# A change to a kernel

A Trainium2 kernel in Tile for eight cores. Each change is traced through the code before it is run; then its result is given, and at the end why.

## The inputs

From the reference program:

~~~python
D_MODEL = 1024
BATCH = 1
SEQ = 2048
DEPTH = 1
D_MIX = D_MODEL
D_HYENA = D_MIX // 2
D_POOL = D_MIX - D_HYENA
HYENA_ORDER = 2
SHORT_CONV = 3
FILTER_EMB = 33
FILTER_HIDDEN = 64
FILTER_INNER = 2
DECAY_TARGET = 1e-2
FAST_DECAY_PCT = 0.3
SLOW_DECAY_PCT = 1.5
POOL_WINDOWS = (2, 4, 8, 16)
N_POOL_GROUPS = len(POOL_WINDOWS)
POOL_GROUP = D_POOL // N_POOL_GROUPS
D_HY_STREAMS = (HYENA_ORDER + 1) * D_HYENA
D_IN_PROJ = D_HY_STREAMS + D_HYENA + 2 * D_POOL
DEEPNORM_ALPHA = (2.0 * DEPTH) ** 0.25
DEEPNORM_BETA = (8.0 * DEPTH) ** -0.25
LN_EPS = 1e-5
kernel_name = "hybrid_hyena_pool_adaln_deepnorm_encoder"
_drawn_inputs = setup_float32
def setup_float32(seed: int = 0) -> dict:
    key = jax.random.key(0)
    ks = jax.random.split(key, 21)
    f32 = jnp.float32
    def nrm(k, shape, scale):
        return jax.random.normal(k, shape, f32) * scale
    n = DEPTH
    return {
        "x": nrm(ks[0], (BATCH, SEQ, D_MODEL), 1.0),
        "c": nrm(ks[1], (BATCH, D_MODEL), 1.0),
        "w_ada": nrm(ks[2], (n, D_MODEL, 3 * D_MODEL), 0.5 * D_MODEL ** -0.5),
        "b_ada": nrm(ks[3], (n, 3 * D_MODEL), 0.02),
        "w_in": nrm(ks[4], (n, D_MODEL, D_IN_PROJ), D_MODEL ** -0.5),
        "b_in": nrm(ks[5], (n, D_IN_PROJ), 0.02),
        "conv_w": nrm(ks[6], (n, SHORT_CONV, D_HY_STREAMS), SHORT_CONV ** -0.5),
        "conv_b": nrm(ks[7], (n, D_HY_STREAMS), 0.02),
        "filt_w1": nrm(ks[8], (n, FILTER_EMB, FILTER_HIDDEN), FILTER_EMB ** -0.5),
        "filt_b1": nrm(ks[9], (n, FILTER_HIDDEN), 0.1),
        "filt_w_inner": nrm(ks[10], (n, FILTER_INNER, FILTER_HIDDEN, FILTER_HIDDEN), FILTER_HIDDEN ** -0.5),
        "filt_b_inner": nrm(ks[11], (n, FILTER_INNER, FILTER_HIDDEN), 0.1),
        "filt_w_out": nrm(ks[12], (n, FILTER_HIDDEN, HYENA_ORDER * 2 * D_HYENA),
                          FILTER_HIDDEN ** -0.5 * (SEQ / 8.0) ** -0.5),
        "filt_freq": 1.0 + nrm(ks[13], (n, FILTER_HIDDEN), 0.1),
        "hyena_bias": nrm(ks[14], (n, HYENA_ORDER, D_HYENA), 1.0),
        "pool_w": nrm(ks[15], (n, N_POOL_GROUPS, POOL_GROUP, POOL_GROUP), POOL_GROUP ** -0.5),
        "pool_scale": 1.0 + nrm(ks[16], (n, D_POOL), 0.1),
        "w_out": nrm(ks[17], (n, D_MIX, D_MODEL), D_MIX ** -0.5 * DEEPNORM_BETA),
        "b_out": nrm(ks[18], (n, D_MODEL), 0.02),
        "ln_g": 1.0 + nrm(ks[19], (n, D_MODEL), 0.05),
        "ln_b": nrm(ks[20], (n, D_MODEL), 0.02),
    }
def setup_float32(seed=0):
    import zlib
    import numpy as np
    out = dict(_drawn_inputs(seed))
    spreads = {}
    factors = {'b_in': 3.832, 'pool_scale': 8.0, 'b_out': 8.0, 'ln_b': 2.95}
    for name, (base, spread) in spreads.items():
        noise = np.random.default_rng([zlib.crc32(name.encode()), seed]).standard_normal(out[name].shape)
        drawn = base * np.exp(spread * noise) if base else spread * noise
        out[name] = jnp.asarray(drawn.astype(out[name].dtype))
    for name, factor in factors.items():
        out[name] = (out[name] * factor).astype(out[name].dtype)
    return out
def setup_inputs():
    return {k: jnp.asarray(v).astype(jnp.bfloat16) for k, v in setup_float32(0).items()}
~~~

## The kernel

This version passes the check below. Parts that the changes do not touch are left out, as marked.

~~~python
import math
from contextlib import ExitStack
import ml_dtypes
import numpy as np
import concourse.bass as bass
import concourse.tile as tile
from concourse import mybir
from concourse.libnrt import PhysicalAddress, get_dma_mask_from_physical, logical_to_physical_core_id
BF = mybir.dt.bfloat16
F32 = mybir.dt.float32
ACT = mybir.ActivationFunctionType
ALU = mybir.AluOpType
GROUPS = [list(range(8))]
L = 2048
N = 4096
MAGIC = 12582912.0
TWO_PI_DOWN = 6.283185
ALPHA = 2.0 ** 0.25
WINDOWS = (2, 4, 8, 16)
def input_shard_spec():
    cores = ("core_a", "core_b", "hbm")
    return {
        "w_ada": (None, None, cores),
        "b_ada": (None, cores),
        "hyena_bias": (None, None, cores),
        "pool_scale": (None, cores),
        "pool_w": (None, ("core_a", "core_b"), None, "hbm"),
    }
def _bf(a):
    return np.ascontiguousarray(np.asarray(a, dtype=np.float64).astype(np.float32).astype(ml_dtypes.bfloat16))
# ... lines 31 to 39 left out
    lo, hi = math.log(1e-2) / 1.5, math.log(1e-2) / 0.3
# ... lines 41 to 50 left out
    k1 = np.arange(32)
# ... lines 52 to 73 left out
    c_, s_ = np.cos(phi), np.sin(phi)
# ... lines 75 to 92 left out
        def block(ti, to, width):
            src = np.arange(128 * ti, 128 * ti + 128)[:, None]
            dst = to + np.arange(width)[None, :]
            m = ((src >= lo_[dst]) & (src < hi_[dst])) / (hi_[dst] - lo_[dst]).astype(np.float64)
            return m - (src == dst)
# ... lines 98 to 102 left out
_C = _constants()
def kernel(tc, ins, outs):
    nc = tc.nc
    out = outs[0]
    ins = {k: v[tuple(slice(None) for _ in v.shape)] for k, v in ins.items()}
    cst = {k: nc.inline_tensor(v, name="c_" + k) for k, v in _C.items()}
    x = ins["x"]
    w_in = ins["w_in"]
    ET = mybir.EngineType
    with ExitStack() as es:
        pool = es.enter_context(tc.sbuf_pool(name="sb", bufs=1))
        pool2 = es.enter_context(tc.sbuf_pool(name="sb2", bufs=2))
        psA = es.enter_context(tc.psum_pool(name="psA", bufs=4))
        psB = es.enter_context(tc.psum_pool(name="psB", bufs=4))
        es.enter_context(tc.manual_schedule(engines={ET.SP, ET.Pool, ET.Activation, ET.PE, ET.DVE}))
        def ps(p=psA, dtype=F32):
            if dtype == BF:
                return p.tile([128, 1024], BF, tag="ps", name="psb")
            return p.tile([128, 512], F32, tag="ps", name="psf")
        def sb(shape, name, dtype=BF, tag=None):
            return pool.tile(shape, dtype, name=name, tag=tag or name)
        PADL = 2
        mats = sb([128, 1024], "mats")
        ID = mats[:, 0:128]
        FA = mats[:, 128:256]
        FU = mats[:, 256:512]
        AI = mats[:, 512:768]
# ... lines 130 to 142 left out
        wsb = sb([128, 8, 384], "wsb")
        wsm = sb([128, 8, 384], "wsm", tag="wz")
        wpin = sb([128, 8, 128], "wpin")
        pw = sb([128, 64], "pw")
        vrows = sb([6, 6, 64], "vrows")
        band = sb([128, 640], "band")
        hE = sb([128, 64, 64], "hE", tag="hEkre")
        wv = w_in[0].rearrange("(k p) (s q) -> p k s q", p=128, q=512)
        wfv = ins["filt_w_out"][0].rearrange("p (o r c) -> p o r c", o=2, r=2)
        def xtile(n):
            return xst[:, n, :]
        def load_x(n):
            for h in range(2):
                nc.sync.dma_start(out=xtile(n)[:, 512 * h:512 * h + 512], in_=x[0, 128 * n:128 * n + 128, 512 * h:512 * h + 512])
# ... lines 157 to 186 left out
        for s_ in (0, 1):
# ... lines 188 to 200 left out
        pB = sb([64, 2052], "pB")
        q1A = sb([128, 2048], "q1A", tag="qA")
        q1B = sb([64, 2048], "q1B")
        sB = sb([64, 2048], "sB")
        for t_ in (pA, pB):
            nc.vector.memset(t_[:, 0:PADL], 0.0)
            nc.vector.memset(t_[:, PADL + 2048:PADL + 2050], 0.0)
        drA = nc.dram_tensor("drA", [2, 32, 4096], BF)
        zz = sb([128, 2, 1024], "zz", tag="zz")
        U = pool.tile([128, 8, 1024], BF, tag="bigA", name="U")
        Ug = pool.tile([128, 2, 8, 512], BF, tag="bigB", name="Ug")
        junk = sb([1, 2], "junk")
        uown = sb([128, 2, 8, 64], "uown", tag="yp")
        def xt_mm(n):
            px = ps(psA, BF)
            for k in range(8):
                nc.tensor.transpose(px[:, 128 * k:128 * k + 128], xtile(n)[:, 128 * k:128 * k + 128], ID)
            return px
        def xt_ev(n, px, act=False):
            d = U[:, :, 128 * n:128 * n + 128]
            s_ = px[:].rearrange("p (k t) -> p k t", k=8)
            if act:
                nc.scalar.copy(d, s_)
            else:
                nc.vector.tensor_copy(d, s_)
        def xt(n, act=False):
            xt_ev(n, xt_mm(n), act)
# ... lines 228 to 251 left out
        vecs = [sb([128, 6], f"vec{m}", F32) for m in range(3)]
        mod = modT[:].rearrange("p r f -> p (r f)")
        sc1 = sb([128, 8], "sc1", F32)
        shb = sb([128, 8], "shb")
        gateb = sb([128, 8], "gateb")
        q1b = [sb([128, 1], f"q1b{m}", F32) for m in range(2)]
        pbias = [sb([128, 1], f"pbias{m}", F32) for m in range(3)]
        def prep_scale(m, ks):
            for k in ks:
                nc.vector.tensor_scalar(out=wsm[:, k, 128 * m:128 * m + 128], in0=wsb[:, k, 128 * m:128 * m + 128],
                                        scalar1=sc1[:, k:k + 1], scalar2=None, op0=ALU.mult)
        def prep_bias(m):
            lo = 64 if m == 2 else 0
            pb = ps(psB)
            for k in range(8):
                nc.tensor.matmul(pb[lo:128, 0:1], lhsT=wsb[:, k, 128 * m + lo:128 * m + 128], rhs=shb[:, k:k + 1], start=(k == 0), stop=(k == 7))
            nc.vector.tensor_add(pbias[m][lo:128, :], pb[lo:128, 0:1], vecs[m][lo:128, 0:1])
            if m < 2:
                nc.vector.scalar_tensor_tensor(out=q1b[m][:], in0=pbias[m][:], scalar=vecs[m][:, 2:3], in1=vecs[m][:, 4:5], op0=ALU.mult, op1=ALU.add)
        def project(m, i, pj, ks):
            for k in ks:
                nc.tensor.matmul(pj[:], lhsT=wsm[:, k, 128 * m:128 * m + 128], rhs=U[:, k, 512 * i:512 * i + 512] if i < 2 else Ug[:, i - 2, :, 64 * k:64 * k + 64], start=(k == 0), stop=(k == 7))
        CUTS = (0, 510, 1022, 1534, 2048)
        def conv_ops(m, np_, p, q1, dst, i):
            v = vecs[m]
            lo, hi = CUTS[i], CUTS[i + 1]
            n = hi - lo
            sl = slice(512 * i, 512 * i + 512)
            ops = []
            if m:
                ops.append(lambda: nc.vector.tensor_scalar(out=q1[0:np_, sl], in0=p[0:np_, PADL + 512 * i:PADL + 512 * i + 512], scalar1=v[0:np_, 2:3],
                                                           scalar2=v[0:np_, 4:5], op0=ALU.mult, op1=ALU.add))
            t_ = {}
            def first():
                t_[0], t_[1] = (pool2.tile([128, 514], BF, name="cq%d" % q) for q in range(2))
                nc.vector.tensor_scalar(out=t_[0][0:np_, 0:n], in0=p[0:np_, PADL + lo - 1:PADL + hi - 1], scalar1=v[0:np_, 1:2], scalar2=None, op0=ALU.mult)
            ops.append(first)
            ops.append(lambda: nc.vector.tensor_scalar(out=t_[1][0:np_, 0:n], in0=p[0:np_, PADL + lo + 1:PADL + hi + 1], scalar1=v[0:np_, 3:4], scalar2=None, op0=ALU.mult))
            ops.append(lambda: nc.vector.tensor_add(t_[0][0:np_, 0:n], q1[0:np_, lo:hi], t_[0][0:np_, 0:n]))
            ops.append(lambda: nc.vector.tensor_add(dst[0:np_, lo:hi], t_[0][0:np_, 0:n], t_[1][0:np_, 0:n]))
            return ops
        def proj_vx(i):
            pj = ps(psA)
            project(0, i, pj, range(8))
            nc.scalar.activation(out=pA[:, PADL + 512 * i:PADL + 512 * i + 512], in_=pj[:], func=ACT.Identity, bias=pbias[0][:])
            if i < 3:
                nc.scalar.activation(out=q1A[:, 512 * i:512 * i + 512], in_=pj[:], func=ACT.Identity, scale=vecs[0][:, 2:3], bias=q1b[0][:])
            else:
                nc.vector.tensor_scalar(out=q1A[:, 512 * i:512 * i + 512], in0=pj[:], scalar1=vecs[0][:, 2:3], scalar2=q1b[0][:], op0=ALU.mult, op1=ALU.add)
        def conv_vx(i):
            for f in conv_ops(0, 128, pA, q1A, sA, i):
                f()
            if i:
                eng = nc.sync if i == 3 else nc.gpsimd
                lo, hi = (0, 512) if i == 1 else ((512, 1024) if i == 2 else (1024, 2048))
                for h in range(2):
                    eng.dma_start(
                        out=drA[h, lo // 64:hi // 64, :].rearrange("a (c b) -> c a b", b=64),
                        in_=sA[64 * h:64 * h + 64, lo:hi].rearrange("p (a b) -> p a b", b=64))
        kk = sb([128, 64, 64], "kk", tag="kkkim")
        wfog = wfo[:].rearrange("p o (g c) -> p c o g", c=2)
        def taps_mm(bb):
            pk = ps(psB)
            for b8 in range(8):
                b = 8 * bb + b8
                for c2 in range(2):
                    nc.tensor.matmul(pk[64 * c2:64 * c2 + 64, 64 * b8:64 * b8 + 64], lhsT=hE[:, b, :],
                                     rhs=wfog[:, c2, :, :], start=True, stop=True)
            return pk
        def taps_mul(bb, pk):
            nc.vector.tensor_mul(
                kk[:, :, 8 * bb:8 * bb + 8].rearrange("p (o g) b -> p b o g", o=2),
                pk[:].rearrange("p (b o g) -> p b o g", b=8, o=2),
                dec[:, 8 * bb:8 * bb + 8, :].unsqueeze(2).to_broadcast([128, 8, 2, 32]))
            if bb == 0:
                for c2 in range(2):
                    p0 = 64 * c2
                    nc.vector.tensor_add(
                        kk[p0:p0 + 1, :, 0], kk[p0:p0 + 1, :, 0],
                        hbias[p0:p0 + 1, :, :].rearrange("p o (g c) -> p c (o g)", c=2)[:, c2, :])
        gbc = sb([128, 1024], "gbc")
        def gate_rows(h):
            pgb = ps(psB)
            for i in range(4):
                k = 4 * h + i
                nc.tensor.matmul(pgb[:, 128 * i:128 * i + 128], lhsT=gateb[:, k:k + 1].to_broadcast([128, 128]), rhs=ID, start=True, stop=True)
            nc.scalar.copy(gbc[:, 512 * h:512 * h + 512], pgb[:])
        hprev = [None]
        def mlp_mm(layer):
            pp = ps(psB)
            if layer == 0:
                for h in range(2):
                    nc.tensor.matmul(pp[64 * h:64 * h + 64, 0:128], lhsT=w1[:], rhs=zt[:, 128 * h:128 * h + 128], start=True, stop=True)
            else:
                nc.tensor.matmul(pp[:, 0:128], lhsT=wi[:, layer - 1, :], rhs=hprev[0][:], start=True, stop=True)
            y = pool2.tile([128, 128], F32, name="mlpy")
            nc.scalar.activation(out=y[:], in_=pp[:, 0:128], func=ACT.Identity, scale=fs[:], bias=fb[:, layer:layer + 1])
            return y
        def mlp_sin(layer, y):
            r = pool2.tile([128, 128], F32, name="mlpr")
            nc.vector.tensor_scalar(out=r[:], in0=y[:], scalar1=MAGIC, scalar2=MAGIC, op0=ALU.add, op1=ALU.subtract)
            nc.vector.tensor_sub(r[:], y[:], r[:])
            if layer < 2:
                hprev[0] = pool2.tile([128, 128], BF, name="mlph")
                nc.scalar.activation(out=hprev[0][:], in_=r[:], func=ACT.Sin, scale=TWO_PI_DOWN)
            else:
                for h in range(2):
                    nc.scalar.activation(out=hsend[:].rearrange("p (b a) -> p b a", a=4)[:, :, 2 * h:2 * h + 2],
                                         in_=r[64 * h:64 * h + 64, :].rearrange("p (b a) -> p b a", a=2), func=ACT.Sin, scale=TWO_PI_DOWN)
# ... lines 361 to 372 left out
        hv = hrecv[:].rearrange("p r (b i) -> p r b i", i=4)
        bfm = sb([128, 32, 128], "bfm")
        bim = sb([128, 32, 128], "bim")
        xres = sb([128, 2, 1024], "xres")
        lng = sb([128, 1024], "lng")
        lnb = sb([128, 1024], "lnb")
        bob = sb([128, 1024], "bob")
# ... lines 380 to 406 left out
        xt(2)
        xt(3, True)
        pv = ps(psB, BF)
        for m in range(3):
            nc.tensor.transpose(pv[:, 8 * m:8 * m + 6], vrows[:, 2 * m:2 * m + 2, :].rearrange("r s q -> r (s q)"), ID[0:6, 0:6])
        for m in range(3):
            nc.vector.tensor_copy(vecs[m][:], pv[:, 8 * m:8 * m + 6])
        prep_bias(0)
        xt(4)
        xt(5, True)
        proj_vx(0)
        xt(6)
        xt(7)
        conv_vx(0)
        nc.vector.tensor_copy(hE[0:64, :, 0:32].rearrange("p b (r i) -> p r b i", i=4), hv)
        nc.vector.tensor_copy(hE[64:128, ::-1, ::-1][:, :, 0:32].rearrange("p b (r i) -> p r b i", i=4), hv)
        proj_vx(1)
        nc.vector.tensor_copy(gateb[:], mod[:, 16:24])
        wo = sb([128, 8, 1024], "wo")
        conv_vx(1)
        pks = [taps_mm(bb) for bb in range(3)]
        proj_vx(2)
        taps_mul(0, pks[0])
        taps_mul(1, pks[1])
        conv_vx(2)
        taps_mul(2, pks[2])
        pks = [taps_mm(bb) for bb in range(3, 6)]
        taps_mul(3, pks[0])
        proj_vx(3)
        taps_mul(4, pks[1])
        conv_vx(3)
        nc.gpsimd.tensor_mul(wsm[:, :, 128:256], wsb[:, :, 128:256], sc1[:].unsqueeze(2).to_broadcast([128, 8, 128]))
        taps_mul(5, pks[2])
        for bb in range(6, 8):
            taps_mul(bb, taps_mm(bb))
        gate_rows(0)
        gate_rows(1)
        for h in range(2):
            nc.sync.dma_start(out=zz[:, h, :], in_=drA[h, :, :].rearrange("a (c f) -> (a c) f", c=4))
        nc.sync.dma_start(out=bim[:, 16:32, :], in_=biv[:, 16:32, :])
        nc.sync.dma_start(out=wo[:, 4:8, :], in_=ins["w_out"][0, 512:1024, :].rearrange("(k p) n -> p k n", p=128))
        nc.sync.dma_start(out=wpin[:], in_=wv[:, :, 4, bass.ds((pid // 2) * 128, 128)])
        nc.sync.dma_start(out=pw[:], in_=ins["pool_w"].rearrange("o g c d -> (o g c) d"))
        nc.sync.dma_start(out=wsb[:, :, 320:384], in_=wv[:, :, 5, bass.ds(pid * 64, 64)])
        nc.sync.dma_start(out=wo[:, 0:4, :], in_=ins["w_out"][0, 0:512, :].rearrange("(k p) n -> p k n", p=128))
        nc.sync.dma_start(out=band[:], in_=cst["band"][bass.ds(pid // 2, 1), :, :].rearrange("o p f -> (o p) f"))
        nc.sync.dma_start(out=bob[:], in_=ins["b_out"].to_broadcast([128, 1024]))
        nc.sync.dma_start(out=xres[:], in_=x[0].rearrange("(j s p) d -> s p j d", j=2, s=8)[bass.ds(pid, 1), :, :, :].rearrange("s p j d -> (s p) j d"))
        for t_, nm in ((lng, "ln_g"), (lnb, "ln_b")):
            nc.sync.dma_start(out=t_[:], in_=ins[nm].to_broadcast([128, 1024]))
        gaf = sb([128, 32, 128], "gaf", tag="gafxr")
        kre = sb([128, 2, 32, 64], "kre", tag="hEkre")
        kim = sb([128, 2, 32, 64], "kim", tag="kkkim2")
        late = []
        pend = [0]
        def post(n):
            while n > 0 and late:
                late.pop(0)()
                n -= 1
        def sync():
            post(len(late))
        def psw(dtype=F32):
            while pend[0] >= 3:
                post(1)
            pend[0] += 1
            return ps(psB, dtype)
        def done():
            pend[0] -= 1
        def evac(*fns):
            late.extend(fns[:-1])
            def last():
                fns[-1]()
                done()
            late.append(last)
        def cp(eng, d, s_):
            if eng == 0:
                return lambda: nc.vector.tensor_copy(d, s_)
            return lambda: nc.scalar.copy(d, s_)
        def spectrum_a(o):
            for q in range(4 * o, 4 * o + 4):
                pg = psw()
                for i in range(8):
                    og = 8 * q + i
                    for ri in range(2):
                        nc.tensor.matmul(pg[64 * ri:64 * ri + 64, 64 * i:64 * i + 64], lhsT=kk[:, og, :],
                                         rhs=FA[:, 64 * ri:64 * ri + 64], start=True, stop=True)
                evac(cp(q % 2, gaf[:, :, 16 * q:16 * q + 16].rearrange("p k c -> p c k"), pg[:].rearrange("p (c k) -> p c k", k=32)))
                yield 0.45
        def spectrum_b(o):
            sync()
            for q in range(4):
                pr = psw()
                for i in range(8):
                    k1 = 8 * q + i
                    nc.tensor.matmul(pr[:, 64 * i:64 * i + 64], lhsT=bfm[:, k1, :], rhs=gaf[:, k1, 64 * o:64 * o + 64], start=True, stop=True)
                kq = slice(8 * q, 8 * q + 8)
                prv = pr[:].rearrange("p (k c) -> p k c", c=64)
                evac(cp(0, kre[0:64, o, kq, :], prv[0:64]), cp(1, kim[64:128, o, kq, :], prv[64:128]))
                if q % 2:
                    k2q = slice(8 * q - 8, 8 * q + 8)
                    late.append(lambda k2q=k2q: (nc.vector if o else nc.gpsimd).tensor_copy(kre[64:128, o, k2q, :], kre[0:64, o, k2q, :]))
                    late.append(lambda k2q=k2q: nc.vector.tensor_scalar(out=kim[0:64, o, k2q, :], in0=kim[64:128, o, k2q, :], scalar1=-1.0, scalar2=None, op0=ALU.mult))
                yield 0.45
        def drain(g):
            for _ in g:
                post(1)
            sync()
        sg = sb([64, 2048], "sg", tag="qA")
        G2T = sb([128, 16, 64], "G2T")
        wpT = sb([128, 8, 128], "wpT")
        pg2 = sb([128, 2052], "pg2", tag="pA")
        pgT = sb([128, 16, 128], "pgT", tag="sA")
        yp = sb([128, 16, 64], "yp", tag="yp")
        xr = sb([128, 2, 1024], "xr", F32, tag="gafxr")
        gob = sb([128, 1024], "gob", F32)
        def work_x2():
            for i in range(4):
                pj = psw()
                project(1, i, pj, range(4))
                yield 1.05
                project(1, i, pj, range(4, 8))
                sl = slice(512 * i, 512 * i + 512)
                evac(lambda sl=sl, i=i, pj=pj: nc.scalar.activation(out=pB[:, PADL + 512 * i:PADL + 512 * i + 512], in_=pj[0:64, :], func=ACT.Identity, bias=pbias[1][0:64, :]),
                     lambda sl=sl, i=i, pj=pj: nc.scalar.activation(out=sg[:, sl], in_=pj[64:128, :], func=ACT.Silu, bias=pbias[1][64:128, :]))
                late.extend(conv_ops(1, 64, pB, q1B, sB, i))
                lo, hi = CUTS[i], CUTS[i + 1]
                late.append(lambda lo=lo, hi=hi: nc.gpsimd.tensor_mul(sB[:, lo:hi], sB[:, lo:hi], sg[:, lo:hi]))
                yield 1.05
        def scale_wo(ks):
            for k in ks:
                nc.gpsimd.tensor_mul(wo[:, k, :], wo[:, k, :], gbc[:])
            if 0 in ks:
                nc.gpsimd.tensor_mul(gob[:], gbc[:], bob[:])
        def work_g2():
            sync()
            pgt = psw(BF)
            for i in range(16):
                nc.tensor.transpose(pgt[:, 64 * i:64 * i + 64], sB[:, 128 * i:128 * i + 128], ID[0:64, 0:64])
            evac(cp(1, G2T[:].rearrange("p i c -> p (i c)"), pgt[:]))
            yield 1.0
        def work_pool_w1():
            ppt = psw(BF)
            for k in range(8):
                nc.tensor.transpose(ppt[:, 128 * k:128 * k + 128], wpin[:, k, :], ID)
            evac(cp(1, wpT[:].rearrange("p k d -> p (k d)"), ppt[:]))
            yield 0.6
        def work_pool_w2():
            sync()
            prep_bias(2)
            pwe = psw()
            for k in range(8):
                nc.tensor.matmul(pwe[:, 64 * k:64 * k + 64], lhsT=wpT[:, k, :], rhs=pw[:], start=True, stop=True)
            s8 = sc1[:].unsqueeze(2).to_broadcast([128, 8, 64])
            evac(lambda: nc.vector.tensor_mul(wsm[:, :, 256:320], pwe[:].rearrange("p (k c) -> p k c", c=64), s8))
            late.append(lambda: nc.vector.tensor_mul(wsm[:, :, 320:384], wsb[:, :, 320:384], s8))
            yield 1.0
        def work_pool():
            sync()
            for i in range(4):
                pj = psw()
                project(2, i, pj, range(4))
                yield 1.05
                project(2, i, pj, range(4, 8))
                sl = slice(512 * i, 512 * i + 512)
                evac(lambda sl=sl, pj=pj: nc.scalar.activation(out=pg2[0:64, sl], in_=pj[0:64, :], func=ACT.Identity, scale=vecs[2][0:64, 5:6]),
                     lambda sl=sl, pj=pj: nc.scalar.activation(out=pg2[64:128, sl], in_=pj[64:128, :], func=ACT.Silu, bias=pbias[2][64:128, :]))
                yield 1.05
        def work_pool_t():
            sync()
            for h in range(2):
                ptt = psw(BF)
                for i in range(8):
                    nc.tensor.transpose(ptt[:, 128 * i:128 * i + 128], pg2[:, 128 * (8 * h + i):128 * (8 * h + i) + 128], ID)
                evac(cp(0, pgT[:, 8 * h:8 * h + 8, :].rearrange("p i c -> p (i c)"), ptt[:]))
                yield 0.6
        def work_band():
            sync()
            for h in range(2):
                pq = psw()
                a0, a1 = 8 * h, 8 * h + 8
                m0, m1 = max(a0, 1), min(a1, 15)
                B_ = [band[:, 128 * b:128 * b + 128] for b in range(5)]
                def mm(lo, hi, b, off, start, stop):
                    nc.tensor.matmul(pq[:, 64 * (lo - a0):64 * (hi - a0)], lhsT=B_[b], rhs=pgT[:, lo + off:hi + off, 0:64],
                                     start=start, stop=stop, skip_group_check=True)
                if h:
                    mm(a0, a1, 3, -1, True, False)
                    mm(15, 16, 2, 0, False, False)
                    mm(a0, m1, 4, 1, False, False)
                else:
                    mm(a0, a1, 4, 1, True, False)
                    mm(0, 1, 0, 0, False, False)
                    mm(m0, a1, 3, -1, False, False)
                mm(m0, m1, 1, 0, False, True)
                evac(lambda h=h, pq=pq: nc.vector.tensor_mul(yp[:, 8 * h:8 * h + 8, :], pq[:].rearrange("p (i c) -> p i c", c=64), pgT[:, 8 * h:8 * h + 8, 64:128]))
                yield 0.9
        def exchange(src, name):
            recv = sb([128, 2, 8, 64], name, tag="z1" if name == "yhr" else name)
            with tc.collective(replica_groups=GROUPS, shared_outs=[recv[:]], sems=1) as cc:
                cc.remote_dma_broadcast_einops(recv[:], src[:].rearrange("p (j s) c -> p j s c", j=2), remote_sem=cc.sems[0],
                                               rearrange="R p j S c -> S p j R c")
                cc.wait_inc(cc.sems[0], 16, acquire=[recv[:]])
            return recv
        def to_lhs(recv, name, p):
            yT = sb([128, 2, 4, 128], name)
            pt_ = ps(p, BF)
            for j in range(2):
                for k in range(4):
                    nc.tensor.transpose(pt_[:, 512 * j + 128 * k:512 * j + 128 * k + 128], recv[:, j, 2 * k:2 * k + 2, :].rearrange("p r c -> p (r c)"), ID)
                if j:
                    nc.vector.tensor_copy(yT[:, j, :, :], pt_[:, 512 * j:512 * j + 512])
                else:
                    nc.scalar.copy(yT[:, j, :, :], pt_[:, 512 * j:512 * j + 512])
            return yT
        work = []
        def fill(us):
            while us > 0 and work:
                try:
                    us -= next(work[0])
                except StopIteration:
                    work.pop(0)
        def call(f, *a):
            f(*a)
            return
            yield
        def long_conv(o, zin):
            ga = pool.tile([128, 32, 64], BF, name="ga", tag="zga")
            def stage_a(q):
                pa = ps()
                for i in range(4):
                    g = 4 * q + i
                    for ri in range(2):
                        nc.tensor.matmul(pa[64 * ri:64 * ri + 64, 128 * i:128 * i + 128], lhsT=zin[:, 64 * g:64 * g + 64],
                                         rhs=FU[:, 128 * ri:128 * ri + 128], start=True, stop=True)
                return pa
            def evac_a(q, pa):
                d = ga[:].rearrange("p k (c g) -> p g c k", c=4)[:, 4 * q:4 * q + 4, :, :]
                s_ = pa[:].rearrange("p (g c k) -> p g c k", c=4, k=32)
                if q % 2:
                    nc.vector.tensor_copy(d, s_)
                else:
                    nc.scalar.copy(d, s_)
            for q in range(4):
                evac_a(q, stage_a(q))
            post(2)
            fill(1.3)
            Q = pool.tile([128, 64, 32], BF, name="Q")
            def stage_u(q):
                pu = ps()
                for i in range(8):
                    k1 = 8 * q + i
                    nc.tensor.matmul(pu[:, 64 * i:64 * i + 64], lhsT=bfm[:, k1, :], rhs=ga[:, k1, :], start=True, stop=True)
                return pu
            def mult(q, pu):
                p12 = pool2.tile([128, 1024], BF, name="p12", tag="mlph")
                us = pool2.tile([128, 512], BF, name="us")
                nc.scalar.copy(us[0:64, :], pu[64:128, :])
                nc.scalar.copy(us[64:128, :], pu[0:64, :])
                nc.vector.tensor_mul(p12[:, 0:512], pu[:], kre[:, o, 8 * q:8 * q + 8, :].rearrange("p k c -> p (k c)"))
                nc.vector.tensor_mul(p12[:, 512:1024], us[:], kim[:, o, 8 * q:8 * q + 8, :].rearrange("p k c -> p (k c)"))
                return p12
            def stage_q(q, p12):
                pq = ps()
                for i in range(8):
                    k1 = 8 * q + i
                    sl = slice(64 * i, 64 * i + 64)
                    nc.tensor.matmul(pq[:, sl], lhsT=bim[:, k1, :], rhs=p12[:, sl], start=True, stop=False)
                    nc.tensor.matmul(pq[:, sl], lhsT=bim[:, k1, :], rhs=p12[:, 512 + 64 * i:512 + 64 * i + 64], start=False, stop=True)
                return pq
            def evac_q(q, pq):
                d = Q[:, :, 8 * q:8 * q + 8].rearrange("p (g c) k -> p k c g", c=4)
                s_ = pq[:].rearrange("p (k c g) -> p k c g", c=4, g=16)
                if q % 2:
                    nc.vector.tensor_copy(d, s_)
                else:
                    nc.scalar.copy(d, s_)
            pu0 = stage_u(0)
            pu1 = stage_u(1)
            m0 = mult(0, pu0)
            fill(1.3)
            m1 = mult(1, pu1)
            pq0 = stage_q(0, m0)
            pu2 = stage_u(2)
            post(2)
            evac_q(0, pq0)
            m2 = mult(2, pu2)
            fill(0.7)
            pq1 = stage_q(1, m1)
            pu3 = stage_u(3)
            post(2)
            evac_q(1, pq1)
            m3 = mult(3, pu3)
            fill(0.7)
            pq2 = stage_q(2, m2)
            post(2)
            evac_q(2, pq2)
            fill(0.7)
            pq3 = stage_q(3, m3)
            post(2)
            evac_q(3, pq3)
            fill(1.2)
            post(2)
            Qf = Q[:].rearrange("p c k -> p (c k)")
            R = pool.tile([128, 16, 2, 64], BF, name="R", tag="dR")
            for h in range(2):
                pr_ = ps(psA, BF)
                for i in range(8):
                    g = 8 * h + i
                    nc.tensor.transpose(pr_[:, 128 * i:128 * i + 128], Qf[:, 128 * g:128 * g + 128], ID)
                d = R[:, 8 * h:8 * h + 8, :, :].rearrange("p g r b -> p (g r b)")
                if h:
                    nc.scalar.copy(d, pr_[:])
                else:
                    nc.vector.tensor_copy(d, pr_[:])
            post(3)
            fill(1.3)
            return R
        prep_bias(1)
        work += [work_x2(), work_pool_w1(), spectrum_a(1), work_pool_w2(), spectrum_b(1), work_pool(), work_g2(), work_pool_t(), work_band()]
        drain(spectrum_a(0))
        fill(1.0)
        drain(spectrum_b(0))
        scale_wo((7, 6, 5, 4))
        R = long_conv(0, zz[:, 0, :])
        z1 = sb([128, 1024], "z1")
        for h in range(2):
            py = ps()
            for ri in range(2):
                nc.tensor.matmul(py[:], lhsT=AI[:, 128 * ri:128 * ri + 128], rhs=R[:, 8 * h:8 * h + 8, ri, :],
                                 start=(ri == 0), stop=(ri == 1))
            nc.vector.tensor_mul(z1[:, 512 * h:512 * h + 512], py[:], zz[:, 1, 512 * h:512 * h + 512])
        post(3)
        fill(1.3)
        post(3)
        R = long_conv(1, z1)
        fill(100.0)
        sync()
        scale_wo((3, 2, 1, 0))
        nc.scalar.activation(out=warm[:], in_=eps[:], func=ACT.Sqrt)
        y2 = sb([128, 16, 64], "y2", tag="wpT")
        for h in range(2):
            py = ps()
            for i in range(8):
                g = 8 * h + i
                for ri in range(2):
                    for par in range(2):
                        nc.tensor.matmul(py[64 * par:64 * par + 64, 64 * i:64 * i + 64], lhsT=R[:, g, ri, :],
                                         rhs=AI2[:, 128 * ri + 64 * par:128 * ri + 64 * par + 64],
                                         start=(ri == 0), stop=(ri == 1), skip_group_check=True)
            dv = y2[:].rearrange("p a (c g) -> p a g c", c=4)[:, :, 8 * h:8 * h + 8, :]
            gv = G2T[:].rearrange("p a (c g) -> p a g c", c=4)[:, :, 8 * h:8 * h + 8, :]
            nc.vector.tensor_mul(dv, py[:].rearrange("p (g c a) -> p a g c", g=8, c=4), gv)
        for j in range(2):
            nc.vector.scalar_tensor_tensor(out=xr[:, j, :], in0=xres[:, j, :], scalar=ALPHA, in1=gob[:], op0=ALU.mult, op1=ALU.add)
        ypT = to_lhs(exchange(yp, "ypr"), "ypT", psB)
        po = [[ps(psB) for n in range(2)] for j in range(2)]
        def out_proj(j, n, yT, k0, first):
            for k in range(4):
                nc.tensor.matmul(po[j][n][:], lhsT=yT[:, j, k, :], rhs=wo[:, k0 + k, 512 * n:512 * n + 512],
                                 start=(first and k == 0), stop=(not first and k == 3), skip_group_check=True)
        yhr = exchange(y2, "yhr")
        for j in range(2):
            for n in range(2):
                out_proj(j, n, ypT, 4, True)
        yhT = to_lhs(yhr, "yhT", psA)
        res = sb([128, 2, 1024], "res", tag="zz")
        allr = [pool.tile([128, 2, 8, 512], BF, tag="big" + t_, name="allr" + t_) for t_ in "AB"]
# ... lines 774 to 776 left out
        for j in range(2):
            s1 = sb([128, 2], f"s1{j}", F32)
            s2 = sb([128, 2], f"s2{j}", F32)
            for n in range(2):
                hv = xr[:, j, 512 * n:512 * n + 512]
                nc.vector.scalar_tensor_tensor(out=hv, in0=po[j][n][:], scalar=1.0, in1=hv, op0=ALU.mult, op1=ALU.add, accum_out=s1[:, n:n + 1])
                sq = pool2.tile([128, 512], BF, name="sq", tag="us")
# ... lines 784 to 797 left out
            for n in range(2):
                sl = slice(512 * n, 512 * n + 512)
                nrm = pool2.tile([128, 512], BF, name="nrm")
# ... lines 801 to 825 left out
~~~

## The check

Each version is built for the chip and then run in the instruction-level simulator with its race detector on. The run must end, and the outputs must be finite and agree with the reference within bounds. A version can fail by a data race, a semaphore race, a deadlock, NaN or inf, wrong values, a read of memory that it has not written, or a refusal by the build. The simulator fills memory that was never written with NaN and refuses most reads of bytes that still belong to an earlier tile. Tile gives a tile its slot at its first write; tiles of one tag take their slots in the order in which the code first writes them, while other ready work may be reordered; a deadlock over slots is found when the kernel is built.

## Change 1, to the kernel above

~~~diff
--- before.py
+++ after.py
@@ -112,8 +112,8 @@
     with ExitStack() as es:
         pool = es.enter_context(tc.sbuf_pool(name="sb", bufs=1))
         pool2 = es.enter_context(tc.sbuf_pool(name="sb2", bufs=2))
-        psA = es.enter_context(tc.psum_pool(name="psA", bufs=4))
-        psB = es.enter_context(tc.psum_pool(name="psB", bufs=4))
+        psA = es.enter_context(tc.psum_pool(name="psA", bufs=5))
+        psB = es.enter_context(tc.psum_pool(name="psB", bufs=3))
         es.enter_context(tc.manual_schedule(engines={ET.SP, ET.Pool, ET.Activation, ET.PE, ET.DVE}))
         def ps(p=psA, dtype=F32):
             if dtype == BF:
@@ -303,7 +303,7 @@
                 f()
             if i:
                 eng = nc.sync if i == 3 else nc.gpsimd
-                lo, hi = (0, 512) if i == 1 else ((512, 1024) if i == 2 else (1024, 2048))
+                lo, hi = (0, 960) if i == 1 else ((960, 1472) if i == 2 else (1472, 2048))
                 for h in range(2):
                     eng.dma_start(
                         out=drA[h, lo // 64:hi // 64, :].rearrange("a (c b) -> c a b", b=64),
@@ -415,32 +415,30 @@
         xt(4)
         xt(5, True)
         proj_vx(0)
+        nc.vector.tensor_copy(hE[0:64, :, 0:32].rearrange("p b (r i) -> p r b i", i=4), hv)
+        nc.vector.tensor_copy(hE[64:128, ::-1, ::-1][:, :, 0:32].rearrange("p b (r i) -> p r b i", i=4), hv)
         xt(6)
         xt(7)
-        conv_vx(0)
-        nc.vector.tensor_copy(hE[0:64, :, 0:32].rearrange("p b (r i) -> p r b i", i=4), hv)
-        nc.vector.tensor_copy(hE[64:128, ::-1, ::-1][:, :, 0:32].rearrange("p b (r i) -> p r b i", i=4), hv)
+        pks = [taps_mm(bb) for bb in range(2)]
         proj_vx(1)
-        nc.vector.tensor_copy(gateb[:], mod[:, 16:24])
-        wo = sb([128, 8, 1024], "wo")
-        conv_vx(1)
-        pks = [taps_mm(bb) for bb in range(3)]
-        proj_vx(2)
         taps_mul(0, pks[0])
         taps_mul(1, pks[1])
+        pks = [taps_mm(bb) for bb in range(2, 4)]
+        conv_vx(0)
+        nc.vector.tensor_copy(gateb[:], mod[:, 16:24])
+        conv_vx(1)
+        wo = sb([128, 8, 1024], "wo")
+        proj_vx(2)
+        taps_mul(2, pks[0])
+        taps_mul(3, pks[1])
+        prep_bias(1)
+        for k in range(8):
+            nc.scalar.activation(out=wsm[:, k, 128:256], in_=wsb[:, k, 128:256], func=ACT.Identity, scale=sc1[:, k:k + 1])
         conv_vx(2)
-        taps_mul(2, pks[2])
-        pks = [taps_mm(bb) for bb in range(3, 6)]
-        taps_mul(3, pks[0])
+        pks = [taps_mm(bb) for bb in range(4, 6)]
         proj_vx(3)
-        taps_mul(4, pks[1])
+        taps_mul(4, pks[0])
         conv_vx(3)
-        nc.gpsimd.tensor_mul(wsm[:, :, 128:256], wsb[:, :, 128:256], sc1[:].unsqueeze(2).to_broadcast([128, 8, 128]))
-        taps_mul(5, pks[2])
-        for bb in range(6, 8):
-            taps_mul(bb, taps_mm(bb))
-        gate_rows(0)
-        gate_rows(1)
         for h in range(2):
             nc.sync.dma_start(out=zz[:, h, :], in_=drA[h, :, :].rearrange("a (c f) -> (a c) f", c=4))
         nc.sync.dma_start(out=bim[:, 16:32, :], in_=biv[:, 16:32, :])
@@ -454,30 +452,49 @@
         nc.sync.dma_start(out=xres[:], in_=x[0].rearrange("(j s p) d -> s p j d", j=2, s=8)[bass.ds(pid, 1), :, :, :].rearrange("s p j d -> (s p) j d"))
         for t_, nm in ((lng, "ln_g"), (lnb, "ln_b")):
             nc.sync.dma_start(out=t_[:], in_=ins[nm].to_broadcast([128, 1024]))
+        taps_mul(5, pks[1])
+        for bb in range(6, 8):
+            taps_mul(bb, taps_mm(bb))
+        gate_rows(0)
+        gate_rows(1)
         gaf = sb([128, 32, 128], "gaf", tag="gafxr")
         kre = sb([128, 2, 32, 64], "kre", tag="hEkre")
         kim = sb([128, 2, 32, 64], "kim", tag="kkkim2")
         late = []
+        latex = []
         pend = [0]
+        seq = [0, 0]
         def post(n):
             while n > 0 and late:
                 late.pop(0)()
+                seq[1] += 1
                 n -= 1
-        def sync():
-            post(len(late))
+        def need(tok):
+            while seq[1] < tok:
+                post(1)
+        def postx(n):
+            while n > 0 and latex:
+                tok, f = latex.pop(0)
+                need(tok)
+                f()
+                n -= 1
         def psw(dtype=F32):
-            while pend[0] >= 3:
+            while pend[0] >= 2:
                 post(1)
             pend[0] += 1
             return ps(psB, dtype)
-        def done():
-            pend[0] -= 1
+        def add(f):
+            late.append(f)
+            seq[0] += 1
+            return seq[0]
         def evac(*fns):
-            late.extend(fns[:-1])
+            for f in fns[:-1]:
+                add(f)
             def last():
                 fns[-1]()
-                done()
-            late.append(last)
+                pend[0] -= 1
+            return add(last)
+        tok = {}
         def cp(eng, d, s_):
             if eng == 0:
                 return lambda: nc.vector.tensor_copy(d, s_)
@@ -490,10 +507,10 @@
                     for ri in range(2):
                         nc.tensor.matmul(pg[64 * ri:64 * ri + 64, 64 * i:64 * i + 64], lhsT=kk[:, og, :],
                                          rhs=FA[:, 64 * ri:64 * ri + 64], start=True, stop=True)
-                evac(cp(q % 2, gaf[:, :, 16 * q:16 * q + 16].rearrange("p k c -> p c k"), pg[:].rearrange("p (c k) -> p c k", k=32)))
+                tok["gaf%d" % o] = evac(cp(q % 2, gaf[:, :, 16 * q:16 * q + 16].rearrange("p k c -> p c k"), pg[:].rearrange("p (c k) -> p c k", k=32)))
                 yield 0.45
         def spectrum_b(o):
-            sync()
+            need(tok["gaf%d" % o])
             for q in range(4):
                 pr = psw()
                 for i in range(8):
@@ -501,16 +518,15 @@
                     nc.tensor.matmul(pr[:, 64 * i:64 * i + 64], lhsT=bfm[:, k1, :], rhs=gaf[:, k1, 64 * o:64 * o + 64], start=True, stop=True)
                 kq = slice(8 * q, 8 * q + 8)
                 prv = pr[:].rearrange("p (k c) -> p k c", c=64)
-                evac(cp(0, kre[0:64, o, kq, :], prv[0:64]), cp(1, kim[64:128, o, kq, :], prv[64:128]))
+                evac(cp(q % 2, kre[0:64, o, kq, :], prv[0:64]), cp(q % 2, kim[64:128, o, kq, :], prv[64:128]))
                 if q % 2:
                     k2q = slice(8 * q - 8, 8 * q + 8)
-                    late.append(lambda k2q=k2q: (nc.vector if o else nc.gpsimd).tensor_copy(kre[64:128, o, k2q, :], kre[0:64, o, k2q, :]))
-                    late.append(lambda k2q=k2q: nc.vector.tensor_scalar(out=kim[0:64, o, k2q, :], in0=kim[64:128, o, k2q, :], scalar1=-1.0, scalar2=None, op0=ALU.mult))
+                    add(lambda k2q=k2q: (nc.vector if o else nc.gpsimd).tensor_copy(kre[64:128, o, k2q, :], kre[0:64, o, k2q, :]))
+                    tok["spec%d" % o] = add(lambda k2q=k2q: nc.vector.tensor_scalar(out=kim[0:64, o, k2q, :], in0=kim[64:128, o, k2q, :], scalar1=-1.0, scalar2=None, op0=ALU.mult))
                 yield 0.45
         def drain(g):
             for _ in g:
                 post(1)
-            sync()
         sg = sb([64, 2048], "sg", tag="qA")
         G2T = sb([128, 16, 64], "G2T")
         wpT = sb([128, 8, 128], "wpT")
@@ -526,61 +542,59 @@
                 yield 1.05
                 project(1, i, pj, range(4, 8))
                 sl = slice(512 * i, 512 * i + 512)
-                evac(lambda sl=sl, i=i, pj=pj: nc.scalar.activation(out=pB[:, PADL + 512 * i:PADL + 512 * i + 512], in_=pj[0:64, :], func=ACT.Identity, bias=pbias[1][0:64, :]),
+                t_ = evac(lambda sl=sl, i=i, pj=pj: nc.scalar.activation(out=pB[:, PADL + 512 * i:PADL + 512 * i + 512], in_=pj[0:64, :], func=ACT.Identity, bias=pbias[1][0:64, :]),
                      lambda sl=sl, i=i, pj=pj: nc.scalar.activation(out=sg[:, sl], in_=pj[64:128, :], func=ACT.Silu, bias=pbias[1][64:128, :]))
-                late.extend(conv_ops(1, 64, pB, q1B, sB, i))
                 lo, hi = CUTS[i], CUTS[i + 1]
-                late.append(lambda lo=lo, hi=hi: nc.gpsimd.tensor_mul(sB[:, lo:hi], sB[:, lo:hi], sg[:, lo:hi]))
+                for f_ in conv_ops(1, 64, pB, q1B, sB, i) + [lambda lo=lo, hi=hi: nc.gpsimd.tensor_mul(sB[:, lo:hi], sB[:, lo:hi], sg[:, lo:hi])]:
+                    latex.append((t_, f_))
                 yield 1.05
         def scale_wo(ks):
             for k in ks:
                 nc.gpsimd.tensor_mul(wo[:, k, :], wo[:, k, :], gbc[:])
-            if 0 in ks:
-                nc.gpsimd.tensor_mul(gob[:], gbc[:], bob[:])
         def work_g2():
-            sync()
+            postx(len(latex))
             pgt = psw(BF)
             for i in range(16):
                 nc.tensor.transpose(pgt[:, 64 * i:64 * i + 64], sB[:, 128 * i:128 * i + 128], ID[0:64, 0:64])
-            evac(cp(1, G2T[:].rearrange("p i c -> p (i c)"), pgt[:]))
+            tok["g2"] = evac(cp(1, G2T[:].rearrange("p i c -> p (i c)"), pgt[:]))
             yield 1.0
         def work_pool_w1():
             ppt = psw(BF)
             for k in range(8):
                 nc.tensor.transpose(ppt[:, 128 * k:128 * k + 128], wpin[:, k, :], ID)
-            evac(cp(1, wpT[:].rearrange("p k d -> p (k d)"), ppt[:]))
+            tok["wpT"] = evac(cp(1, wpT[:].rearrange("p k d -> p (k d)"), ppt[:]))
             yield 0.6
         def work_pool_w2():
-            sync()
+            need(tok["wpT"])
             prep_bias(2)
             pwe = psw()
             for k in range(8):
                 nc.tensor.matmul(pwe[:, 64 * k:64 * k + 64], lhsT=wpT[:, k, :], rhs=pw[:], start=True, stop=True)
             s8 = sc1[:].unsqueeze(2).to_broadcast([128, 8, 64])
             evac(lambda: nc.vector.tensor_mul(wsm[:, :, 256:320], pwe[:].rearrange("p (k c) -> p k c", c=64), s8))
-            late.append(lambda: nc.vector.tensor_mul(wsm[:, :, 320:384], wsb[:, :, 320:384], s8))
+            tok["pw"] = add(lambda: nc.vector.tensor_mul(wsm[:, :, 320:384], wsb[:, :, 320:384], s8))
             yield 1.0
         def work_pool():
-            sync()
+            need(tok["pw"])
             for i in range(4):
                 pj = psw()
                 project(2, i, pj, range(4))
                 yield 1.05
                 project(2, i, pj, range(4, 8))
                 sl = slice(512 * i, 512 * i + 512)
-                evac(lambda sl=sl, pj=pj: nc.scalar.activation(out=pg2[0:64, sl], in_=pj[0:64, :], func=ACT.Identity, scale=vecs[2][0:64, 5:6]),
+                tok["pg2"] = evac(lambda sl=sl, pj=pj: nc.scalar.activation(out=pg2[0:64, sl], in_=pj[0:64, :], func=ACT.Identity, scale=vecs[2][0:64, 5:6]),
                      lambda sl=sl, pj=pj: nc.scalar.activation(out=pg2[64:128, sl], in_=pj[64:128, :], func=ACT.Silu, bias=pbias[2][64:128, :]))
                 yield 1.05
         def work_pool_t():
-            sync()
+            need(tok["pg2"])
             for h in range(2):
                 ptt = psw(BF)
                 for i in range(8):
                     nc.tensor.transpose(ptt[:, 128 * i:128 * i + 128], pg2[:, 128 * (8 * h + i):128 * (8 * h + i) + 128], ID)
-                evac(cp(0, pgT[:, 8 * h:8 * h + 8, :].rearrange("p i c -> p (i c)"), ptt[:]))
+                tok["pgT"] = evac(cp(0, pgT[:, 8 * h:8 * h + 8, :].rearrange("p i c -> p (i c)"), ptt[:]))
                 yield 0.6
         def work_band():
-            sync()
+            need(tok["pgT"])
             for h in range(2):
                 pq = psw()
                 a0, a1 = 8 * h, 8 * h + 8
@@ -598,7 +612,7 @@
                     mm(0, 1, 0, 0, False, False)
                     mm(m0, a1, 3, -1, False, False)
                 mm(m0, m1, 1, 0, False, True)
-                evac(lambda h=h, pq=pq: nc.vector.tensor_mul(yp[:, 8 * h:8 * h + 8, :], pq[:].rearrange("p (i c) -> p i c", c=64), pgT[:, 8 * h:8 * h + 8, 64:128]))
+                tok["yp"] = evac(lambda h=h, pq=pq: nc.vector.tensor_mul(yp[:, 8 * h:8 * h + 8, :], pq[:].rearrange("p (i c) -> p i c", c=64), pgT[:, 8 * h:8 * h + 8, 64:128]))
                 yield 0.9
         def exchange(src, name):
             recv = sb([128, 2, 8, 64], name, tag="z1" if name == "yhr" else name)
@@ -649,21 +663,24 @@
             for q in range(4):
                 evac_a(q, stage_a(q))
             post(2)
-            fill(1.3)
+            postx(2)
+            fill(1.1)
             Q = pool.tile([128, 64, 32], BF, name="Q")
             def stage_u(q):
-                pu = ps()
+                pu, pus = ps(), ps()
                 for i in range(8):
                     k1 = 8 * q + i
                     nc.tensor.matmul(pu[:, 64 * i:64 * i + 64], lhsT=bfm[:, k1, :], rhs=ga[:, k1, :], start=True, stop=True)
-                return pu
-            def mult(q, pu):
+                for i in range(8):
+                    k1 = 8 * q + i
+                    for h in range(2):
+                        nc.tensor.matmul(pus[64 * h:64 * h + 64, 64 * i:64 * i + 64], lhsT=bfm[:, k1, 64 - 64 * h:128 - 64 * h], rhs=ga[:, k1, :],
+                                         start=True, stop=True)
+                return pu, pus
+            def mult(q, u):
                 p12 = pool2.tile([128, 1024], BF, name="p12", tag="mlph")
-                us = pool2.tile([128, 512], BF, name="us")
-                nc.scalar.copy(us[0:64, :], pu[64:128, :])
-                nc.scalar.copy(us[64:128, :], pu[0:64, :])
-                nc.vector.tensor_mul(p12[:, 0:512], pu[:], kre[:, o, 8 * q:8 * q + 8, :].rearrange("p k c -> p (k c)"))
-                nc.vector.tensor_mul(p12[:, 512:1024], us[:], kim[:, o, 8 * q:8 * q + 8, :].rearrange("p k c -> p (k c)"))
+                nc.vector.tensor_mul(p12[:, 0:512], u[0][:], kre[:, o, 8 * q:8 * q + 8, :].rearrange("p k c -> p (k c)"))
+                nc.vector.tensor_mul(p12[:, 512:1024], u[1][:], kim[:, o, 8 * q:8 * q + 8, :].rearrange("p k c -> p (k c)"))
                 return p12
             def stage_q(q, p12):
                 pq = ps()
@@ -676,35 +693,37 @@
             def evac_q(q, pq):
                 d = Q[:, :, 8 * q:8 * q + 8].rearrange("p (g c) k -> p k c g", c=4)
                 s_ = pq[:].rearrange("p (k c g) -> p k c g", c=4, g=16)
-                if q % 2:
-                    nc.vector.tensor_copy(d, s_)
-                else:
-                    nc.scalar.copy(d, s_)
-            pu0 = stage_u(0)
-            pu1 = stage_u(1)
-            m0 = mult(0, pu0)
-            fill(1.3)
-            m1 = mult(1, pu1)
+                nc.scalar.copy(d, s_)
+            need(tok["spec%d" % o])
+            u0 = stage_u(0)
+            u1 = stage_u(1)
+            m0 = mult(0, u0)
+            post(2)
+            fill(0.8)
+            m1 = mult(1, u1)
             pq0 = stage_q(0, m0)
-            pu2 = stage_u(2)
+            u2 = stage_u(2)
+            evac_q(0, pq0)
             post(2)
-            evac_q(0, pq0)
-            m2 = mult(2, pu2)
-            fill(0.7)
+            postx(1)
+            fill(0.6)
+            m2 = mult(2, u2)
             pq1 = stage_q(1, m1)
-            pu3 = stage_u(3)
+            u3 = stage_u(3)
+            evac_q(1, pq1)
             post(2)
-            evac_q(1, pq1)
-            m3 = mult(3, pu3)
-            fill(0.7)
+            postx(1)
+            fill(0.6)
+            m3 = mult(3, u3)
             pq2 = stage_q(2, m2)
+            evac_q(2, pq2)
             post(2)
-            evac_q(2, pq2)
-            fill(0.7)
+            postx(2)
+            fill(0.9)
             pq3 = stage_q(3, m3)
-            post(2)
             evac_q(3, pq3)
-            fill(1.2)
+            postx(2)
+            fill(1.0)
             post(2)
             Qf = Q[:].rearrange("p c k -> p (c k)")
             R = pool.tile([128, 16, 2, 64], BF, name="R", tag="dR")
@@ -718,15 +737,19 @@
                     nc.scalar.copy(d, pr_[:])
                 else:
                     nc.vector.tensor_copy(d, pr_[:])
-            post(3)
+            post(2)
+            postx(2)
             fill(1.3)
             return R
-        prep_bias(1)
-        work += [work_x2(), work_pool_w1(), spectrum_a(1), work_pool_w2(), spectrum_b(1), work_pool(), work_g2(), work_pool_t(), work_band()]
+        work += [work_x2(), work_pool_w1(), spectrum_a(1), work_pool_w2(), spectrum_b(1), work_pool(), work_g2(), call(scale_wo, (1, 0)), work_pool_t(), work_band()]
+        fill(2.1)
         drain(spectrum_a(0))
         fill(1.0)
+        post(2)
         drain(spectrum_b(0))
         scale_wo((7, 6, 5, 4))
+        nc.gpsimd.tensor_mul(gob[:], gbc[:], bob[:])
+        scale_wo((3, 2))
         R = long_conv(0, zz[:, 0, :])
         z1 = sb([128, 1024], "z1")
         for h in range(2):
@@ -735,13 +758,15 @@
                 nc.tensor.matmul(py[:], lhsT=AI[:, 128 * ri:128 * ri + 128], rhs=R[:, 8 * h:8 * h + 8, ri, :],
                                  start=(ri == 0), stop=(ri == 1))
             nc.vector.tensor_mul(z1[:, 512 * h:512 * h + 512], py[:], zz[:, 1, 512 * h:512 * h + 512])
-        post(3)
-        fill(1.3)
-        post(3)
+        post(2)
+        postx(2)
+        fill(1.2)
+        for j in range(2):
+            latex.append((0, lambda j=j: nc.vector.scalar_tensor_tensor(out=xr[:, j, :], in0=xres[:, j, :], scalar=ALPHA, in1=gob[:], op0=ALU.mult, op1=ALU.add)))
         R = long_conv(1, z1)
         fill(100.0)
-        sync()
-        scale_wo((3, 2, 1, 0))
+        post(len(late))
+        postx(len(latex))
         nc.scalar.activation(out=warm[:], in_=eps[:], func=ACT.Sqrt)
         y2 = sb([128, 16, 64], "y2", tag="wpT")
         for h in range(2):
@@ -756,10 +781,8 @@
             dv = y2[:].rearrange("p a (c g) -> p a g c", c=4)[:, :, 8 * h:8 * h + 8, :]
             gv = G2T[:].rearrange("p a (c g) -> p a g c", c=4)[:, :, 8 * h:8 * h + 8, :]
             nc.vector.tensor_mul(dv, py[:].rearrange("p (g c a) -> p a g c", g=8, c=4), gv)
-        for j in range(2):
-            nc.vector.scalar_tensor_tensor(out=xr[:, j, :], in0=xres[:, j, :], scalar=ALPHA, in1=gob[:], op0=ALU.mult, op1=ALU.add)
         ypT = to_lhs(exchange(yp, "ypr"), "ypT", psB)
-        po = [[ps(psB) for n in range(2)] for j in range(2)]
+        po = [[ps(psA if j else psB) for n in range(2)] for j in range(2)]
         def out_proj(j, n, yT, k0, first):
             for k in range(4):
                 nc.tensor.matmul(po[j][n][:], lhsT=yT[:, j, k, :], rhs=wo[:, k0 + k, 512 * n:512 * n + 512],
~~~

### Trace

1. The hunks, in order.
 - PSUM pools: psA 4 to 5 slots, psB 4 to 3.
 - `conv_vx`: the column ranges sent to drA become 0:960, 960:1472 and 1472:2048.
 - Middle section: the hE copies, taps, `conv_vx(0)` and `prep_bias(1)` move. The m=1 part of wsm is scaled by eight ACT instructions in place of one Pool multiply. taps 5 to 7 and the gate rows move behind the DMAs.
 - Queues: `sync` and `done` go; `seq`, `need`, `latex`, `postx`, `add` and `tok` arrive; the `pend` limit is 2.
 - Work functions: tokens replace full flushes; the x2 convolution goes to `latex`.
 - `long_conv`: a second product `pus` replaces the ACT half swap `us`; the fill budgets change.
 - Tail: gob, `scale_wo` and the xr writes move earlier; po[1] comes from psA.

2. PSUM total: 5+3 = 8 tiles, each padded to one 2 KiB bank, which is exactly the eight banks per partition that the Trainium skill's PSUM page gives. It fits.

3. drA ranges. `conv_vx(1)` finishes sA up to CUTS[2] = 1022, so 0:960 is written. `conv_vx(2)` reaches 1534, above 1472; `conv_vx(3)` reaches 2048. The rows are 0:15, 15:23 and 23:32, so all 32 are covered once. The zz loads come after all three sends. Does `conv_vx(1)`, placed before `proj_vx(2)`, read pA too far? Its last shifted read is data column 1022, and `proj_vx(1)` fills up to 1023. It does not.

4. psB in the middle section. taps 0 and 1 hold two slots and their `taps_mul` is written before the next pair. taps 2 and 3 hold two until their multiplies. `prep_bias(1)` then takes one and empties it with its own DVE add. taps 4 and 5 hold two; `taps_mul(4)` and `taps_mul(5)` precede `taps_mm(6)`. The peak is two. Lines 380 to 406 are left out, so whether they hold four psB tiles at once cannot be seen.

5. Early reads. hE is copied from hrecv before `taps_mm(0)`, in the same trace order as before. dec, wfo and hbias have no visible load after line 406, so their loads come earlier in the code. The ACT loop `scale=sc1[:, k:k + 1]` reads wsb[:, k, 128:256]; the only later wsb load is 320:384, so these columns belong to the earlier code. The scale is an F32 [128,1] operand, which ScalarE takes as a per-partition pointer. `vecs[1]`, needed by `prep_bias(1)`, is written before `prep_bias(0)`.

6. Can `need` or `psw` spin in Python for ever? `need` runs while seq[1] < tok, and every token is a value of seq[0] returned by `add`. All surviving appends to `late` go through `add`, and each `post` pop raises seq[1], so the count is reached. `psw` spins if pend = 2 and `late` is empty. A tile counted in pend without a queued evacuation exists only while one generator is stopped between its two `project` halves. Generators in `work` run one at a time, and `drain` queues its evacuation before each yield. So with pend = 2 at least one evacuation is in `late`. The loop ends.

7. Three psB slots in the work phase: pend is at most 2, and `prep_bias(2)` takes an uncounted third that it empties at once. After `fill(1.0)` the half-done pj of x2 is held through `spectrum_b(0)`. It occupies one slot, and two remain for tiles whose evacuations are emitted by `psw`. Slots come from a free pool, so the held one does not block the others.

8. Are the tokens present when asked for? The budgets run by hand:
 - `fill(2.1)`: two x2 yields of 1.05, remainder 0. `fill(1.0)`: a third.
 - `long_conv(0)`: 1.1 takes two (5 done); 0.8, 0.6 and 0.6 take one each (8 done).
 - 0.9: x2 ends, pool_w1 costs 0.6, spectrum_a(1) q=4 follows.
 - 1.0: q = 5, 6, 7. The closing 1.3: pool_w2 at 1.0, then spectrum_b(1) q=0.
 - Outside, `fill(1.2)`: 0.75, 0.30, -0.15, so q = 1, 2, 3.
 Thus `tok["spec1"]` has its final value, from q=3, before `long_conv(1)` asks for it. wpT and pw are likewise set before their `need`, since each `add` precedes its yield.

9. xr shares the tag gafxr with gaf at bufs=1. Could an xr write come before gaf's last read, with a cycle over the slot? The xr entries join `latex` only after the `fill(1.2)` of step 8. By then all four gaf matmul batches of spectrum_b(1) are written, with their gaf evacuations forced by `need(tok["gaf1"])` and their psB slots freed through `psw`. The slot can be released without any later instruction. gob is written on Pool before `long_conv(0)`, so its value is there for xr.

10. The `latex` order. Each x2 block queues six entries: five conv operations and the sg multiply, tagged with its own evacuation token. Block 0 reads pB data columns up to 511, block 1 up to 1023, block 3 up to the memset pad: each within blocks already evacuated. Entries are FIFO, so the cq pair is allocated by `first` before use. `work_g2` runs `postx(len(latex))` before transposing sB, so every sB column is complete.

11. psA in `long_conv`. u0 and u1 take four slots, pq0 the fifth. u2 needs u0's two, freed by `mult(0)`, already written. pq1 takes one u1 slot, and u3 takes the other plus pq0's, which `evac_q(0)` has emptied. pq2 and pq3 use u2's slots after `mult(2)`. The pr_ tiles follow `mult(3)`. Each reuse waits only on earlier code.

12. The `pus` values. For h=0 the weights bfm columns 64:128 go to output partitions 0:64; for h=1 columns 0:64 go to 64:128. That is pu with its halves exchanged, which is what `us` held, now unrounded fp32. Each matmul is a complete group; the has_written clear that `first_mm` makes over the bank removes no data, as the Trainium skill's PSUM page states, and nothing accumulates here. The second multiply has one PSUM input, u[1], and one SBUF input, kim, so it is legal on VectorE. p12 has two slots: m2 is written after `stage_q(0, m0)`, m3 after `stage_q(1, m1)`.

13. kre and kim: both copies of a batch now use one engine, with partitions unchanged. The final kim negate is the last entry of spectrum_b, so `need(tok["spec0"])` covers all kre and kim pieces. `wo` blocks 7 to 4, 3 and 2, then 1 and 0 are scaled once each; the last pair runs from `work`, which `fill(100.0)` empties before out_proj.

14. The tail. po[0] takes two of three psB slots after pt_ is evacuated. po[1] takes two of psA's five, and yhT's tile a third. The y2 products read G2T after `post(len(late))`.

15. Weighing: no printed line gives a failing order. The riskiest new access is the early xr write into gaf's slot, closed by the budget count that ends spectrum_b(1) in `fill(1.2)`. What remains open is whether left-out lines need a fourth psB slot. The forecast is a pass.

Verdict before the run: it passes the check (chance of passing: 82 in 100).

### Result

The version passed the check.

## Why change 1 passed

A near version deadlocked:

~~~text
concourse.bass_interp.DeadlockException: Deadlock detected!
Tile psf_1757 (needed by I-1775, InstMatmult from kernel.py::788) is waiting for a slot of tag 'ps' of pool 'psB' (bufs=3); all of that tag's slots are held by psf_1754, psf_1755, psf_1756.
If the tiles on a line above must be live at the same time, raise bufs= for their tag or give some of them another tag.
Core 0, ins I-1776, InstMatmult from kernel.py::788 deadlocked waiting for instruction I-1775, InstMatmult from kernel.py::788 to start in instruction I-1776
Core 0, ins I-1777, InstMatmult from kernel.py::788 deadlocked waiting for instruction I-1776, InstMatmult from kernel.py::788 to start in instruction I-1777
[cut]
~~~

From that version to this one:

~~~diff
--- before.py
+++ after.py
@@ -783,5 +783,5 @@
             nc.vector.tensor_mul(dv, py[:].rearrange("p (g c a) -> p a g c", g=8, c=4), gv)
         ypT = to_lhs(exchange(yp, "ypr"), "ypT", psB)
-        po = [[ps(psB) for n in range(2)] for j in range(2)]
+        po = [[ps(psA if j else psB) for n in range(2)] for j in range(2)]
         def out_proj(j, n, yT, k0, first):
             for k in range(4):
~~~

The change cuts pool psB to `bufs=3`, but four output accumulators must be live together. `out_proj` runs over all four `po[j][n]` with `ypT` and `first=True`, which leaves each accumulation open. They are finished with `yhT` (the calls are likely in left-out lines) and read only later, at `in0=po[j][n][:]`. No slot can be freed between the first pass and the second.

The line that keeps this right is `po = [[ps(psA if j else psB) for n in range(2)] for j in range(2)]`. Two accumulators sit in psB, two in psA, whose five slots also hold the tile of `to_lhs(yhr, "yhT", psA)`.

The near version differs only there: all four used psB. Its message says psf_1757, needed by matmul I-1775, waits for a slot of tag 'ps' of psB (bufs=3), held by psf_1754, psf_1755 and psf_1756. By the diff's line numbers kernel.py::788 is the matmul in `out_proj`, which writes only `po`, so the holders are `po[0][0]`, `po[0][1]`, `po[1][0]`, with `po[1][1]` waiting. The message and the code give the rule: tiles live at the same time must not exceed their tag's slots. The kernel before the change had the same four in psB, protected by `bufs=4`. The near version's deadlock was found while building, so no program reached a chip.

The trace in hindsight. The forecast was right. Step 14 decided it: two of three psB slots for po[0], two of five psA slots for po[1] and a third for yhT's tile, which is exactly the line the near version lacks. It gave the count in one line and did not say why all four accumulators stay live. One sentence of step 6 is inexact: it says that every token is returned by `add`, while the two xr entries of `latex` carry the literal 0, which `need` passes at once. Step 8's budgets recount correctly: spectrum_b(1) ends in `fill(1.2)`. Step 15 ranked the xr write as riskiest, while the near version broke at po. The pass settles the open doubt of steps 4 and 15, whether left-out lines need a fourth psB slot at once. Step 5's placing of the dec, wfo and hbias loads rested on left-out lines.

To carry over. When a change takes slots from one PSUM pool for another, count the accumulators that stay open between two passes over them against the new `bufs`, not only the tiles in the rescheduled middle.
